# A change to a kernel

A Trainium2 kernel in Tile for eight cores. Each change is traced through the code before it is run; then its result is given, and at the end why.

## The inputs

From the reference program:

~~~python
D_MODEL = 2048
BATCH = 1
SEQ = 512
DEPTH = 1
GRID_W = 64
CTX_LEN = 256
MLA_HEADS = 8
MLA_NOPE = 128
MLA_ROPE = 64
MLA_QK_DIM = MLA_NOPE + MLA_ROPE
MLA_V = 128
MLA_Q_RANK = 512
MLA_KV_RANK = 256
NA_HEADS = 8
NA_HEAD_DIM = 128
NA_KH = 8
NA_KW = 16
MLA_OUT = MLA_HEADS * MLA_V
NA_WIDTH = NA_HEADS * NA_HEAD_DIM
MIX_WIDTH = MLA_OUT + NA_WIDTH
IN_MLA = MLA_Q_RANK + MLA_KV_RANK + MLA_ROPE
IN_WIDTH = IN_MLA + 3 * NA_WIDTH
N_EXPERTS = 16
EC_CAPACITY_FACTOR = 2
D_EXPERT = 1024
ROPE_THETA = 10000.0
EPS = 1e-6
Q_BLOCK = 128
N_MOD = 6
MLA_SCALE = MLA_QK_DIM ** -0.5
NA_SCALE = NA_HEAD_DIM ** -0.5
kernel_name = "hybrid_mla_natten_ec_moe_dit"
_drawn_inputs = setup_float32
def setup_float32(seed: int = 0) -> dict:
    key = jax.random.key(0)
    ks = jax.random.split(key, 32)
    f32 = jnp.float32
    D = D_MODEL
    def nrm(k, shape, scale):
        return jax.random.normal(k, shape, f32) * scale
    def gain(k, shape):
        return 1.0 + 0.02 * jax.random.normal(k, shape, f32)
    return {
        "x": nrm(ks[0], (BATCH, SEQ, D), 1.0),
        "c": nrm(ks[1], (BATCH, D), 1.0),
        "ctx": nrm(ks[2], (BATCH, CTX_LEN, D), 1.0),
        "c_ctx": nrm(ks[3], (D,), 1.0),
        "w_mod": nrm(ks[4], (DEPTH, D, N_MOD * D), 0.5 * D ** -0.5),
        "b_mod": nrm(ks[5], (DEPTH, N_MOD * D), 0.01),
        "g_norm1": gain(ks[6], (DEPTH, D)),
        "w_in": nrm(ks[7], (DEPTH, D, IN_WIDTH), D ** -0.5),
        "g_qa": gain(ks[8], (DEPTH, MLA_Q_RANK)),
        "w_qb": nrm(ks[9], (DEPTH, MLA_Q_RANK, MLA_HEADS * MLA_QK_DIM), MLA_Q_RANK ** -0.5),
        "g_kva": gain(ks[10], (DEPTH, MLA_KV_RANK)),
        "w_kvb": nrm(ks[11], (DEPTH, MLA_KV_RANK, MLA_HEADS * (MLA_NOPE + MLA_V)), MLA_KV_RANK ** -0.5),
        "g_q_mla": gain(ks[12], (DEPTH, MLA_QK_DIM)),
        "g_k_mla": gain(ks[13], (DEPTH, MLA_QK_DIM)),
        "g_q_na": gain(ks[14], (DEPTH, NA_HEAD_DIM)),
        "g_k_na": gain(ks[15], (DEPTH, NA_HEAD_DIM)),
        "rpb_na": nrm(ks[16], (DEPTH, NA_HEADS, 2 * NA_KH - 1, 2 * NA_KW - 1), 0.1),
        "g_out_mla": gain(ks[17], (DEPTH, MLA_OUT)),
        "g_out_na": gain(ks[18], (DEPTH, NA_WIDTH)),
        "w_out": nrm(ks[19], (DEPTH, MIX_WIDTH, D), MIX_WIDTH ** -0.5),
        "g_norm2": gain(ks[20], (DEPTH, D)),
        "w_router": nrm(ks[21], (DEPTH, D, N_EXPERTS), D ** -0.5),
        "w_gate": nrm(ks[22], (DEPTH, N_EXPERTS, D, D_EXPERT), D ** -0.5),
        "w_up": nrm(ks[23], (DEPTH, N_EXPERTS, D, D_EXPERT), D ** -0.5),
        "w_down": nrm(ks[24], (DEPTH, N_EXPERTS, D_EXPERT, D), D_EXPERT ** -0.5),
    }
def setup_float32(seed=0):
    import zlib
    import numpy as np
    out = dict(_drawn_inputs(seed))
    spreads = {}
    factors = {'b_mod': 3.359,
     'g_norm1': 8.0,
     'g_qa': 8.0,
     'g_kva': 8.0,
     'g_q_mla': 8.0,
     'g_k_mla': 8.0,
     'g_q_na': 8.0,
     'g_k_na': 8.0,
     'rpb_na': 8.0,
     'g_out_mla': 8.0,
     'g_out_na': 8.0,
     'g_norm2': 8.0}
    for name, (base, spread) in spreads.items():
        noise = np.random.default_rng([zlib.crc32(name.encode()), seed]).standard_normal(out[name].shape)
        drawn = base * np.exp(spread * noise) if base else spread * noise
        out[name] = __import__('jax').numpy.asarray(drawn.astype(out[name].dtype))
    for name, factor in factors.items():
        out[name] = (out[name] * factor).astype(out[name].dtype)
    return out
def setup_inputs():
    return {k: jnp.asarray(v).astype(jnp.bfloat16) for k, v in setup_float32(0).items()}
~~~

## The kernel

This version passes the check below. Parts that the changes do not touch are left out, as marked.

~~~python
import numpy as np
import ml_dtypes
import concourse.bass as bass
from concourse import mybir
BF = mybir.dt.bfloat16
H = mybir.dt.float16
F32 = mybir.dt.float32
A = mybir.AluOpType
AF = mybir.ActivationFunctionType
AX = mybir.AxisListType.X
EPS = 1e-6
ALL = ("core_a", "core_b", "hbm")
GRP = [list(range(8))]
def input_shard_spec():
    return {
        "w_qb": (None, None, ALL),
        "w_kvb": (None, None, ALL),
        "rpb_na": (None, ALL, None, None),
        "g_out_mla": (None, ALL),
        "g_out_na": (None, ALL),
        "w_out": (None, None, ALL),
        "g_norm2": (None, ALL),
# ... lines 23 to 26 left out
    }
def _tables():
    p = np.arange(128)
    inv = 10000.0 ** (-np.arange(16, dtype=np.float64) / 16)
# ... lines 31 to 35 left out
    ac = np.where(isrow, 0.0, c[None, :] * inv[f % 16][:, None])
    def ab(fn, sign):
        a = np.where(isrow, fn(ar) * sign, 0.0)
        b = np.where(isrow, 0.0, fn(ac) * sign)
        return np.concatenate([a, b], axis=1)
# ... lines 41 to 43 left out
    tq = np.where(quarter < 2, ab(np.cos, one), ab(np.sin, qs))
    tk1 = ab(np.cos, one)
    tk2 = ab(np.sin, np.where(quarter == 0, 1.0, -1.0))
# ... lines 47 to 49 left out
    col = 0
# ... lines 51 to 67 left out
class _Mem:
    SIZE = {BF: 2, H: 2, F32: 4}
    def __init__(self, pool, total):
        self.pool, self.holes, self.used = pool, [(0, total)], {}
    def alloc(self, shape, dt, name, top=False):
# ... lines 73 to 83 left out
        t = self.pool.tile(shape, dt, name=name, offset=off)
        self.used[t.tensor.name] = (off, off + n)
        return t
    def fits(self, n, spare=0):
        return any(b - a >= n for a, b in self.holes) and sum(b - a for a, b in self.holes) >= n + spare
    def free(self, *tiles):
        for t in tiles:
            self.holes.append(self.used.pop(t.tensor.name))
        self.holes.sort()
        out = []
        for a, b in self.holes:
            if out and out[-1][1] == a:
                out[-1] = (out[-1][0], b)
            else:
                out.append((a, b))
        self.holes = out
def kernel(tc, ins, outs):
    nc = tc.nc
    out = outs[0]
    rope_d, mask_d, selm_d = [nc.inline_tensor(a, name=n) for a, n in zip(_tables(), ("ropec", "maskc", "selmc"))]
    pid = nc.sync.partition_id()
    x, ctx, w_in, w_mod = ins["x"], ins["ctx"], ins["w_in"], ins["w_mod"]
    sync_dep = mybir.DependencyInfo(mybir.DependencyClass.Sync, mybir.DependencyReason.DATA)
    with tc.sbuf_pool(name="all", bufs=1, reuse_waits="tile") as G, tc.tile_pool(name="dram", bufs=1, space=bass.MemoryType.DRAM) as DR, tc.psum_pool(name="ps", bufs=1) as PS:
        mem = _Mem(G, 206 * 1024)
        gt, free = mem.alloc, mem.free
        def b1(dt=F32, n=512):
            return PS.tile([128, n], dt, name="b1", tag="b1", bufs=4)
        def b2(n=1024):
            return PS.tile([128, n], F32, name="b2", tag="b2", bufs=2)
        def after(ins_, dep):
            tc.add_manual_dep(ins_.ins, dep.ins.name, sync_dep, reason="order of the loads")
            return ins_
        line = []
        def queue(d):
            if len(line) >= 3:
                after(d, line[-3])
            line.append(d)
            return d
        every_mod = gt([128, 8, 8], F32, "every_mod")
        every_h = [gt([128, 8, 4, 96], H, f"every_h{q}") for q in range(4)]
        every_p = gt([128, 8, 768], H, "every_p")
        every_on = gt([128, 8, 260], F32, "every_on")
        every_om = gt([128, 8, 260], F32, "every_om")
# ... lines 128 to 134 left out
        nc.vector.memset(prmB[:], 0.0)
        bm = ins["b_mod"]
        nc.scalar.dma_start(out=prmA[0:16, :], in_=ins["c"][0, :].rearrange("(a b) -> a b", b=128))
        nc.scalar.dma_start(out=prmA[16:32, :], in_=ins["c_ctx"][:].rearrange("(a b) -> a b", b=128))
        nc.scalar.dma_start(out=prmA[36:52, :], in_=ins["g_norm1"][0, :].rearrange("(a b) -> a b", b=128))
        wq_s = gt([128, 4, 192], BF, "wq_s")
        wkv_s = gt([128, 2, 256], BF, "wkv_s")
        ropec = gt([128, 216], F32, "ropec_s")
        maskt = gt([128, 1280], BF, "maskt")
        nc.scalar.dma_start(out=wq_s[:], in_=ins["w_qb"][0].rearrange("(k p) c -> p k c", p=128))
        nc.scalar.dma_start(out=maskt[:], in_=mask_d[:, :])
        nc.scalar.dma_start(out=wkv_s[:], in_=ins["w_kvb"][0].rearrange("(k p) c -> p k c", p=128))
        nc.scalar.dma_start(out=ropec[:], in_=rope_d[:, :])
        xt = gt([96, 2048], BF, "xt")
        wm = [gt([128, 16, 256], BF, f"wm{ch}") for ch in range(2)]
        for ch in range(2):
            nc.sync.dma_start(out=prmA[32 + 2 * ch:34 + 2 * ch, :], in_=bm[0, bass.ds(pid * 256 + 2048 * ch, 256)].rearrange("(a b) -> a b", b=128))
        nc.sync.dma_start(out=xt[0:64, :], in_=x[0, bass.ds(pid * 64, 64), :])
        nc.sync.dma_start(out=xt[64:96, :], in_=ctx[0, bass.ds(pid * 32, 32), :])
        def load_mod(ch, t, k0, k1):
            return nc.sync.dma_start(out=t[:, k0:k1, :], in_=w_mod[0, 128 * k0:128 * k1, bass.ds(pid * 256 + 2048 * ch, 256)].rearrange("(k p) c -> p k c", p=128))
        for k in (0, 8):
            for ch in range(2):
                load_mod(ch, wm[ch], k, k + 8)
        wi = gt([128, 16, 512], BF, "wi")
        def load_wi(i):
            off = (0, 832, 832 + 1024, 832 + 2048)[i]
            return nc.sync.dma_start(out=wi[:, :, 128 * i:128 * i + 128], in_=w_in[0, :, bass.ds(pid * 128 + off, 128)].rearrange("(k p) c -> p k c", p=128))
# ... lines 163 to 173 left out
        padt = gt([15, 64], BF, "padt")
        nc.vector.memset(padt[:], 0.0)
        nc.sync.dma_start(out=padt[:, 16:47], in_=ins["rpb_na"][0, 0])
        padd = DR.tile([15, 64], BF, name="padd")
# ... lines 178 to 181 left out
        idh = gt([128, 128], H, "idh")
# ... lines 183 to 211 left out
        free(tid, tdx, tcol)
        def rsq(o, i, scale, eps, lbias, tmp):
            nc.scalar.activation(tmp, i, AF.Ln, bias=eps, scale=scale)
            nc.scalar.activation(o, tmp, AF.Exp, bias=lbias, scale=-0.5)
# ... lines 216 to 225 left out
        qa_c, kva_c = colB[:, 16:20], colB[:, 20:22]
        gqn, gkn, gqr, gkr, gqna, gkna, gom, gon = (colB[:, i:i + 1] for i in range(22, 30))
# ... lines 228 to 230 left out
        loaded = {}
        def prefetch(n, spare=0):
            for _ in range(n):
                if not pend or not mem.fits(8192, spare):
                    return
                nm, j, c = pend.pop(0)
                t = gt([128, 16, 256], BF, f"e_{nm}{j}{c}", top=True)
                if nm == "w_down":
                    v = t[:].rearrange("p k f -> p (k f)").rearrange("p (k f) -> p k f", k=8)
                    src = ins[nm][0, j, :, 512 * c:512 * c + 512].rearrange("(k p) f -> p k f", p=128)
                else:
                    v, src = t[:], ins[nm][0, j, :, 256 * c:256 * c + 256].rearrange("(k p) f -> p k f", p=128)
                n_ = v.shape[1] // 2
                for h_ in range(2):
                    queue(nc.sync.dma_start(out=v[:, n_ * h_:n_ * h_ + n_, :], in_=src[:, n_ * h_:n_ * h_ + n_, :]))
                loaded[nm, j, c] = (t, v)
        with tc.collective(replica_groups=GRP, shared_outs=[t[:] for t in shared], sems=len(shared)) as cc:
            sems = {t.tensor.name: s for t, s in zip(shared, cc.sems)}
            def bcast(dst, src, **kw):
                s = sems[dst.tensor.name]
                cc.remote_dma_broadcast_einops(dst[:], src, remote_sem=s, **kw)
                trig = cc.last_trigger
                cc.wait_inc(s, 16, acquire=[dst[:]])
                return trig
# ... lines 255 to 307 left out
            nc.vector.tensor_copy(colB[96:128, 24:26], colB[0:32, 24:26])
            free(prmB)
            def hl(k):
                return every_h[k // 4][:, :, k % 4, 0:64].rearrange("p r (b c) -> p b r c", c=16)
            def hc(k):
                return every_h[k // 4][:, :, k % 4, 64:96]
            bias3 = gt([128, 8, 48], BF, "bias3")
            pa = padd[:]
            for r in range(8):
                src = bass.AP(tensor=pa.tensor, offset=pa.offset + r * 64, ap=[[1, 16], [64, 8], [1, 48]])
                nc.sync.dma_start(out=bias3[16 * r:16 * r + 16, :, :], in_=src)
            pp, pk, pq = b2(768), b2(768), b1()
            def proj(dst, w0, k, with_ctx):
                nc.tensor.matmul(dst[:, 0:512].rearrange("p (b r c) -> p b r c", b=4, r=8), wi[:, k, w0:w0 + 128], hl(k), start=k == 0, stop=k == 15)
                if with_ctx:
                    nc.tensor.matmul(dst[:, 512:768].rearrange("p (r c) -> p r c", r=8), wi[:, k, w0:w0 + 128], hc(k), start=k == 0, stop=k == 15)
            for q in range(4):
                for k in range(4 * q, 4 * q + 4):
                    proj(pp, 0, k, True)
            p_own = gt([128, 768], H, "p_own")
            nc.vector.tensor_copy(p_own[:, 0:512], pp[:, 0:512])
            nc.scalar.copy(p_own[:, 512:768], pp[:, 512:768])
            t_p = bcast(every_p, p_own[:], repeat="R p f -> S p R f")
            wq = gt([128, 4, 256], H, "wq")
            wkv = gt([128, 2, 256], H, "wkv")
            for k in range(4):
                g = qa_c[:, k:k + 1]
                nc.vector.tensor_scalar(wq[:, k, 0:192], wq_s[:, k, :], g, None, A.mult)
                nc.vector.tensor_scalar(wq[:, k, 192:224], wq_s[:, k, 160:192], g, None, A.mult)
                nc.vector.tensor_scalar(wq[:, k, 224:256], wq_s[:, k, 128:160], g, None, A.mult)
            for k in range(2):
                nc.vector.tensor_scalar(wkv[:, k, :], wkv_s[:, k, :], kva_c[:, k:k + 1], None, A.mult)
            tq = gt([128, 512], F32, "tq")
            tk1 = gt([128, 512], F32, "tk1")
            tk2 = gt([128, 512], F32, "tk2")
            for i, (t, gcol) in enumerate(((tq, gqr), (tk1, gkr), (tk2, gkr))):
                o = 72 * i
                t4 = t[:].rearrange("p (b r c) -> p b r c", b=4, r=8)
                for b in range(4):
                    nc.vector.tensor_tensor(out=t4[:, b], in0=ropec[:, o:o + 8].unsqueeze(2).to_broadcast([128, 8, 16]), in1=ropec[:, o + 8 + 16 * b:o + 24 + 16 * b].unsqueeze(1).to_broadcast([128, 8, 16]), op=A.add)
                nc.vector.tensor_scalar(t[:], t[:], gcol, None, A.mult)
            gqk = gt([128, 1], F32, "gqk")
            nc.vector.tensor_tensor(out=gqk[:], in0=gqn, in1=gkn, op=A.mult)
            nab = gt([128, 1280], BF, "nab")
            col = 0
            for b in range(4):
                d0, d1 = (0 if b else 1), (3 if b < 3 else 2)
                n = (d1 - d0) * 128
                nc.vector.tensor_tensor(out=nab[:, col:col + n].rearrange("p (d r c) -> p d r c", r=8, c=16), in0=maskt[:, col:col + n].rearrange("p (d r c) -> p d r c", r=8, c=16), in1=bias3[:].rearrange("p r (d c) -> p d r c", c=16)[:, d0:d1], op=A.add)
                col += n
            free(wq_s, wkv_s, maskt, bias3, padt)
            def later_mod(chs):
                for ch in chs:
                    wm.append(gt([128, 16, 256], BF, f"wm{ch}"))
                    for k in (0, 8):
                        queue(after(load_mod(ch, wm[ch], k, k + 8), t_p))
            queue(after(load_wi(1), t_p))
            queue(after(load_wi(3), t_p))
            later_mod((2, 3))
            wo = gt([128, 16, 256], BF, "wo")
            wos = ins["w_out"][0].rearrange("(k p) c -> p k c", p=128)
            for k in (8, 0):
                queue(after(nc.sync.dma_start(out=wo[:, k:k + 8, :], in_=wos[:, k:k + 8, :]), t_p))
# ... lines 371 to 419 left out
            zku = gt([128, 768], F32, "zku")
            nc.vector.tensor_tensor(out=zku[:], in0=zk[:], in1=rkv[:], op=A.mult)
            sz = gt([128, 768], BF, "sz")
            nc.scalar.activation(sz[:], zku[:], AF.Square)
            ps1 = b2(768)
            for (u, v) in halves:
                nc.tensor.matmul(ps1[:, u:v], ones_b[0:64, :], spe[:, u:v], start=True, stop=False)
                nc.tensor.matmul(ps1[:, u:v], ones_b[:], sz[:, u:v], start=False, stop=True)
            qz = gt([128, 2, 512], F32, "qz")
            nc.vector.tensor_tensor(out=qz[:, 1, :], in0=zq[:, 512:1024], in1=tq[:], op=A.mult)
            nc.vector.tensor_scalar(qz[:, 0, :], zq[:, 0:512], gqk[:], None, A.mult)
            sq_ps = b1()
            nc.tensor.matmul(sq_ps[:], ones_b[:], szq[:, 0, :], start=True, stop=False)
            nc.tensor.matmul(sq_ps[:], ones_b[0:64, :], szq[0:64, 1, :], start=False, stop=True)
            scq = b1()
            for k in range(4):
                nc.tensor.matmul(scq[:], ones_b[:], sqp[:, k, :], start=k == 0, stop=k == 3)
            scq_s = gt([128, 512], F32, "scq_s")
            nc.scalar.activation(scq_s[:], scq[:], AF.Copy, scale=EPS * 192.0 / 512.0)
            nc.vector.tensor_tensor(out=scq_s[:], in0=scq_s[:], in1=sq_ps[:], op=A.add)
            rqm = gt([128, 512], F32, "rqm")
            rsq(rqm[:], scq_s[:], 1.0 / 192, eps2_c, ls192, lnq[:])
            rk_m = gt([128, 768], F32, "rk_m")
            rsq(rk_m[:], ps1[:], 1.0 / 192, eps_c, zero_c, lnt[:])
            qm = gt([128, 2, 512], H, "qm")
            km = gt([128, 2, 768], H, "km")
            kr = b2(768)
# ... lines 447 to 459 left out
            for t in range(6):
                for k in range(2):
                    nc.tensor.matmul(pvm[:, 128 * t:128 * t + 128], evp[:, 4 + k, 128 * t:128 * t + 128], wkv[:, k, 128:256], start=k == 0, stop=k == 1)
            vm = gt([128, 6, 128], H, "vm")
            nc.vector.tensor_tensor(out=vm[:], in0=pvm[:].rearrange("p (t d) -> p t d", t=6), in1=rv[:, 1, 0:6].unsqueeze(2).to_broadcast([128, 6, 128]), op=A.mult)
            for k in range(16):
                proj(pq, 128, k, False)
            vn = gt([128, 6, 128], H, "vn")
            qn_f = gt([128, 512], F32, "qn_f")
            nc.scalar.copy(qn_f[:], pq[:])
            pv = b2(768)
            for k in range(16):
                proj(pv, 384, k, True)
            vnT = gt([128, 768], H, "vnT")
            nc.scalar.copy(vnT[:], pv[:])
            tpv = b1(H, 1024)
            for t in range(6):
                nc.tensor.transpose(tpv[:, 128 * t:128 * t + 128], vnT[:, 128 * t:128 * t + 128], idh[:])
            nc.vector.tensor_copy(vn[:].rearrange("p t d -> p (t d)"), tpv[:, 0:768])
            free(vnT)
            nc.scalar.activation(sq[:, 0, 0:512], qn_f[:], AF.Square)
            qnT = gt([128, 512], H, "qnT")
            knT = gt([128, 768], H, "knT")
            rq = gt([128, 512], F32, "rq")
            rk = gt([128, 768], F32, "rk")
            ssq = b1()
            nc.tensor.matmul(ssq[:], ones_b[:], sq[:, 0, 0:512], start=True, stop=True)
            ssk = b2(768)
            for (u, v) in halves:
                nc.tensor.matmul(ssk[:, u:v], ones_b[:], sq[:, 1, u:v], start=True, stop=True)
            rsq(rq[:], ssq[:], 1.0 / 128, eps_c, ls128, lnt[:, 0:512])
            rsq(rk[:], ssk[:], 1.0 / 128, eps_c, zero_c, lnt[:])
            nc.vector.scalar_tensor_tensor(out=qnT[:], in0=qn_f[:], scalar=gqna, in1=rq[:], op0=A.mult, op1=A.mult)
            nc.vector.scalar_tensor_tensor(out=knT[:], in0=kn_f[:], scalar=gkna, in1=rk[:], op0=A.mult, op1=A.mult)
            free(wi, every_p, sqp, skv, spe, rkv, zku, rk_m, sz, kk, tk1, tk2, tq, wq, wkv, szq, scq_s, rqm, qz, lnq, rv, *every_h)
            later_mod((4, 5))
            scb = gt([128, 16, 64], H, "scb")
            nc.gpsimd.tensor_copy(scb[:], sc[:, 0:16].unsqueeze(2).to_broadcast([128, 16, 64]))
            def mod_late(pair, dsts):
                pb = b1(F32, 256)
                for h_, i in enumerate(pair):
                    nc.tensor.matmul(pb[64 * h_:64 * h_ + 64, :], ones_b[0:1, 0:64], rows[:, i, :], start=True, stop=False, skip_group_check=True)
                for k in range(16):
                    for h_, i in enumerate(pair):
                        nc.tensor.matmul(pb[64 * h_:64 * h_ + 64, :], scb[:, k, :], wm[2 + i][:, k, :], start=False, stop=k == 15, skip_group_check=True)
                for h_, (i, dst) in enumerate(zip(pair, dsts)):
                    src = pb[64 * h_:64 * h_ + 64, :]
                    if i == 2:
                        pg = b1(F32, 256)
                        nc.tensor.matmul(pg[:], ones_b[0:1, :], rows[:, 4, :], start=True, stop=True)
                        g2b = gt([128, 256], F32, "g2b")
                        nc.vector.tensor_copy(g2b[:], pg[:])
                        for o in range(2):
                            nc.vector.scalar_tensor_tensor(out=dst[64 * o:64 * o + 64, :], in0=src, scalar=1.0, in1=g2b[64 * h_:64 * h_ + 64, :], op0=A.add, op1=A.mult)
                        free(g2b)
                    else:
                        nc.vector.tensor_copy(dst[0:64, :], src)
                        nc.scalar.copy(dst[64:128, :], src)
            prefetch(30, 40000)
            st = gt([128, 8, 3], F32, "st")
            Pb = [gt([128, 768], H, f"P{i}") for i in range(3)]
            Pt = [gt([128, 768], H, f"Pt{i}") for i in range(3)]
            sob = gt([128, 512], BF, "so")
            turn = [0]
            def soft(i, S, P, n):
                nm, sm, ri = st[:, i, 0:1], st[:, i, 1:2], st[:, i, 2:3]
                nc.vector.tensor_reduce(out=nm, in_=S, axis=AX, op=A.max, negate=True)
                nc.scalar.activation(P[:, 0:n], S, AF.Exp, bias=nm, accum_out=sm)
                nc.vector.reciprocal(out=ri, in_=sm)
                nc.vector.tensor_scalar(P[:, 0:n], P[:, 0:n], ri, None, A.mult)
            def finish(oT, gcol, dstt, every):
                nc.scalar.activation(sob[:], oT[:], AF.Square)
                nc.vector.tensor_scalar(dstt[:, 0:256].bitcast(H), oT[:], gcol, None, A.mult)
                sp = b1(F32, 4)
                for b in range(4):
                    nc.tensor.matmul(sp[:, b:b + 1], sob[:, 128 * b:128 * b + 128], ones_b[:, 0:1], start=True, stop=True)
                nc.vector.tensor_copy(dstt[:, 256:260], sp[:])
                return bcast(every, dstt[:], repeat="R p f -> S p R f")
            def attend(i, S, l0, vals, oT, b):
                n = 768 - l0
                w = turn[0] % 3
                turn[0] += 1
                P, pts = Pb[w], Pt[w]
                soft(i, S[:, l0:768], P, n)
                nb = n // 128
                tp = b1(H, 1024)
                for j in range(nb):
                    nc.tensor.transpose(tp[:, 128 * j:128 * j + 128], P[:, 128 * j:128 * j + 128], idh[:])
                (nc.vector.tensor_copy if i % 2 else nc.scalar.copy)(pts[:, 0:n], tp[:, 0:n])
                for j in range(nb):
                    nc.tensor.matmul(oT[:, 128 * b:128 * b + 128], vals[j], pts[:, 128 * j:128 * j + 128], start=j == 0, stop=j == nb - 1)
            onT, omT = b1(), b1()
            on_s = gt([128, 260], F32, "on_s")
            om_s = gt([128, 260], F32, "om_s")
            col = 0
            for b in range(4):
                k0, k1 = max(b - 1, 0), min(b + 2, 4)
                n = (k1 - k0) * 128
                S = b2(768)
                l0 = 512 - n
                nc.tensor.matmul(S[:, l0:512], qnT[:, 128 * b:128 * b + 128], knT[:, 128 * k0:128 * k1], start=True, stop=False)
                nc.tensor.matmul(S[:, l0:512], flipb[:], nab[:, col:col + n], start=False, stop=True)
                nc.tensor.matmul(S[:, 512:768], qnT[:, 128 * b:128 * b + 128], knT[:, 512:768], start=True, stop=True)
                col += n
                attend(b, S, l0, [vn[:, kk_, :] for kk_ in list(range(k0, k1)) + [4, 5]], onT, b)
            t_on = finish(onT, gon, on_s, every_on)
            for b in range(4):
                S = b2(768)
                for (u, v) in halves:
                    for i in range(2):
                        nc.tensor.matmul(S[:, u:v], qm[:, i, 128 * b:128 * b + 128], km[:, i, u:v], start=i == 0, stop=i == 1)
                attend(4 + b, S, 0, [vm[:, j, :] for j in range(6)], omT, b)
            t_om = finish(omT, gom, om_s, every_om)
            mod_late((0, 2), (gate1, a2))
            mod_late((1, 3), (sh2, gate2))
            free(*wm[2:], scb, qnT, knT, vn, vm, qm, km, qn_f, kn_f, sq, rq, rk, lnt, nab, st, sob, *Pb, *Pt)
            prefetch(30, 34000)
            x1 = gt([128, 4, 256], F32, "x1")
            z = gt([128, 4, 256], H, "z")
# ... lines 579 to 591 left out
            for m in range(2):
                nc.tensor.transpose(tp2[:, 128 * m:128 * m + 128], sh2h[:, 128 * m:128 * m + 128], idh[:])
            nc.vector.tensor_copy(s2T[:].rearrange("p m t -> p (m t)"), tp2[:, 0:256])
            def inv(i, e):
                nc.vector.reduce_sum(out=rs[:, i, :], in_=e[:, :, 256:260].rearrange("p r b -> p b r"), axis=AX)
                rsq(rab[:, i, :], rs[:, i, :], 1.0 / 1024, eps_c, zero_c, rsl[:, i, :])
            def merge(i, e):
                res = []
                for b in range(4):
                    if b % 2 == 0:
                        p_ = b1()
                    o = p_[:, 256 * (b % 2):256 * (b % 2) + 256]
                    for k in range(8):
                        nc.tensor.matmul(o, e[:, k, 64 * b:64 * b + 64].bitcast(H), wo[:, 8 * i + k, :], start=k == 0, stop=k == 7)
                    res.append(o)
                return res
            inv(1, every_on)
            for b, pa in enumerate(merge(1, every_on)):
                nc.vector.scalar_tensor_tensor(out=tmp[:, b, :], in0=pa, scalar=rab[:, 1, b:b + 1], in1=gate1[:], op0=A.mult, op1=A.mult)
                nc.vector.tensor_tensor(out=tmp[:, b, :], in0=tmp[:, b, :], in1=x_own[:, b, :], op=A.add)
            inv(0, every_om)
            for b, pa in enumerate(merge(0, every_om)):
                nc.vector.scalar_tensor_tensor(out=x1[:, b, :], in0=pa, scalar=rab[:, 0, b:b + 1], in1=gate1[:], op0=A.mult, op1=A.mult)
                nc.vector.tensor_tensor(out=x1[:, b, :], in0=x1[:, b, :], in1=tmp[:, b, :], op=A.add)
                nc.vector.tensor_tensor(out=z[:, b, :], in0=x1[:, b, :], in1=a2[:], op=A.mult)
                nc.scalar.activation(x1q[:, b, :], x1[:, b, :], AF.Square, accum_out=lg[:, 64 + b:65 + b])
                tpz = b1(H, 1024)
                for m in range(2):
                    nc.tensor.transpose(tpz[:, 128 * m:128 * m + 128], z[:, b, 128 * m:128 * m + 128], idh[:])
                nc.scalar.copy(zT[:, :, 128 * b:128 * b + 128], tpz[:, 0:256].rearrange("p (m t) -> p m t", m=2))
            pl = b1(F32, 128)
            for b in range(4):
                for m in range(2):
# ... lines 625 to 667 left out
            for b in range(4):
                nc.gpsimd.tensor_scalar(h2f[:, b, :], z[:, b, :], r2[:, b:b + 1], None, A.mult)
                nc.gpsimd.tensor_tensor(out=h2[:, b, :], in0=h2f[:, b, :], in1=sh2[:], op=A.add)
            for b in range(4):
                nc.vector.tensor_tensor(out=Pm[:, b], in0=iotaE[:], in1=rank16[:, b, :].unsqueeze(1).to_broadcast([128, 64, 16]), op=A.is_equal)
            for m in range(2):
                for n in range(2):
                    px = b1()
                    for b in range(4):
                        nc.tensor.matmul(px[:], h2[:, b, 128 * m:128 * m + 128], Pm[:, b].rearrange("p s e -> p (s e)")[:, 512 * n:512 * n + 512], start=b == 0, stop=b == 3)
                    (nc.scalar.copy if n else nc.vector.tensor_copy)(xo[:, m, :].rearrange("p (e s) -> p s e", e=16)[:, 32 * n:32 * n + 32, :], px[:].rearrange("p (s e) -> p s e", e=16))
            t_x = bcast(xsT, xo[:], rearrange="R p m (S f) -> S p R m f")
            Po = gt([128, 4, 2, 64], F32, "Po")
            for b in range(4):
                nc.vector.tensor_tensor(out=Po[:, b], in0=iotaE[:, :, 0].unsqueeze(1).to_broadcast([128, 2, 64]), in1=rnk[:, b, :].unsqueeze(2).to_broadcast([128, 2, 64]), op=A.is_equal)
            pgs = b1(F32, 2)
            for b in range(4):
                nc.tensor.matmul(pgs[:], Po[:, b].rearrange("p j s -> p (j s)"), own[:, :, b], start=b == 0, stop=b == 3)
            gsl = gt([128, 1], F32, "gsl")
            for j in range(2):
                nc.vector.tensor_copy(gsl[64 * j:64 * j + 64, :], pgs[64 * j:64 * j + 64, j:j + 1])
            free(tot, lo, mx, own, ownt, rnk, junk, h2, h2f, xo, Po, thr, z, sh2, a2, gate1, x_own, selm, wr, rows, every_l, iotaE, flipb, ddh)
        Gm = gt([128, 8, 512], H, "Gm")
        y_all = gt([128, 8, 256], BF, "y_all")
        act = gt([128, 2, 8, 64], BF, "act")
        ysb = gt([128, 2048], BF, "ysb")
        fin = gt([128, 4, 256], BF, "fin")
        sgs = [gt([128, 2, 64], F32, f"sg{i}") for i in range(2)]
        prefetch(30)
        xk = xsT[:].rearrange("p r m f -> p (r m) f")
        for r in range(8):
            pg = b1(H, 1024)
            for b in range(4):
                for j in range(2):
                    nc.tensor.transpose(pg[64 * j:64 * j + 64, 128 * b:128 * b + 128], Pm[:, b, :, 2 * r + j], idh[:])
            (nc.scalar.copy if r % 2 else nc.vector.tensor_copy)(Gm[:, r, :], pg[:, 0:512])
        free(Pm)
        prefetch(30)
        for j in range(2):
            for c in range(4):
                ps = b1(F32, 256)
                pv4 = ps[:].rearrange("p (i t s) -> p i t s", i=2, t=2)
                for i, nm in enumerate(("w_gate", "w_up")):
                    w, wv = loaded[nm, j, c]
                    for t in range(2):
                        for k in range(16):
                            nc.tensor.matmul(pv4[:, i, t, :], wv[:, k, 128 * t:128 * t + 128], xk[:, k, 64 * j:64 * j + 64], start=k == 0, stop=k == 15)
                sg = sgs[c % 2]
                nc.scalar.activation(sg[:], pv4[:, 0], AF.Silu)
                nc.vector.tensor_tensor(out=act[:, j, 2 * c:2 * c + 2, :], in0=sg[:], in1=pv4[:, 1], op=A.mult)
                free(loaded["w_gate", j, c][0], loaded["w_up", j, c][0])
                prefetch(30, 18000)
        allf = [gt([128, 8, 256], BF, f"allf{b}") for b in range(4)]
        prefetch(30)
        with tc.collective(replica_groups=GRP, shared_outs=[t[:] for t in (y_all, *allf)], sems=5) as cc:
            py = [b2(), b2()]
            for c in range(4):
                o = py[c // 2][:, 512 * (c % 2):512 * (c % 2) + 512]
                for k in range(8):
                    for j in range(2):
                        nc.tensor.matmul(o[64 * j:64 * j + 64, :], act[:, j, k, :], loaded["w_down", j, c][1][:, k, :], start=k == 0, stop=k == 7, skip_group_check=True)
                nc.vector.tensor_scalar(ysb[:, 512 * c:512 * c + 512], o, gsl[:], None, A.mult)
            cc.remote_dma_broadcast_einops(y_all[:], ysb[:], remote_sem=cc.sems[0], rearrange="R p (S f) -> S p R f")
            cc.wait_inc(cc.sems[0], 16, acquire=[y_all[:]])
            for b in range(4):
                po = b1(F32, 256)
                for r in range(8):
                    nc.tensor.matmul(po[:], Gm[:, r, 128 * b:128 * b + 128], y_all[:, r, :], start=r == 0, stop=r == 7)
                nc.vector.tensor_tensor(out=po[:], in0=po[:], in1=gate2[:], op=A.mult)
                nc.vector.tensor_tensor(out=fin[:, b, :], in0=po[:], in1=x1[:, b, :], op=A.add)
                cc.remote_dma_broadcast_einops(allf[b][:], fin[:, b, :], remote_sem=cc.sems[1 + b], repeat="R p f -> S p R f")
                cc.wait_inc(cc.sems[1 + b], 16, acquire=[allf[b][:]])
            for b in range(4):
                (nc.sync if b % 2 else nc.scalar).dma_start(out=out[0].rearrange("(r b c) d -> b r c d", r=8, b=4)[b], in_=allf[b][:].rearrange("p s f -> p (s f)"))
~~~

## The check

Each version is built for the chip and then run in the instruction-level simulator with its race detector on. The run must end, and the outputs must be finite and agree with the reference within bounds. A version can fail by a data race, a semaphore race, a deadlock, NaN or inf, wrong values, a read of memory that it has not written, or a refusal by the build. The simulator fills memory that was never written with NaN and refuses most reads of bytes that still belong to an earlier tile. Tile gives a tile its slot at its first write; tiles of one tag take their slots in the order in which the code first writes them, while other ready work may be reordered; a deadlock over slots is found when the kernel is built.

## Change 1, to the kernel above

~~~diff
--- before.py
+++ after.py
@@ -108,7 +108,9 @@
         mem = _Mem(G, 206 * 1024)
         gt, free = mem.alloc, mem.free
         def b1(dt=F32, n=512):
-            return PS.tile([128, n], dt, name="b1", tag="b1", bufs=4)
+            return PS.tile([128, n], dt, name="b1", tag="b1", bufs=2)
+        def bl(dt=F32, n=512):
+            return PS.tile([128, n], dt, name="bl", tag="bl", bufs=2)
         def b2(n=1024):
             return PS.tile([128, n], F32, name="b2", tag="b2", bufs=2)
         def after(ins_, dep):
@@ -142,9 +144,9 @@
         ropec = gt([128, 216], F32, "ropec_s")
         maskt = gt([128, 1280], BF, "maskt")
         nc.scalar.dma_start(out=wq_s[:], in_=ins["w_qb"][0].rearrange("(k p) c -> p k c", p=128))
-        nc.scalar.dma_start(out=maskt[:], in_=mask_d[:, :])
-        nc.scalar.dma_start(out=wkv_s[:], in_=ins["w_kvb"][0].rearrange("(k p) c -> p k c", p=128))
-        nc.scalar.dma_start(out=ropec[:], in_=rope_d[:, :])
+        nc.gpsimd.dma_start(out=maskt[:], in_=mask_d[:, :])
+        nc.gpsimd.dma_start(out=wkv_s[:], in_=ins["w_kvb"][0].rearrange("(k p) c -> p k c", p=128))
+        nc.gpsimd.dma_start(out=ropec[:], in_=rope_d[:, :])
         xt = gt([96, 2048], BF, "xt")
         wm = [gt([128, 16, 256], BF, f"wm{ch}") for ch in range(2)]
         for ch in range(2):
@@ -316,7 +318,7 @@
             for r in range(8):
                 src = bass.AP(tensor=pa.tensor, offset=pa.offset + r * 64, ap=[[1, 16], [64, 8], [1, 48]])
                 nc.sync.dma_start(out=bias3[16 * r:16 * r + 16, :, :], in_=src)
-            pp, pk, pq = b2(768), b2(768), b1()
+            pp, pk, pq = b2(768), b2(768), bl()
             def proj(dst, w0, k, with_ctx):
                 nc.tensor.matmul(dst[:, 0:512].rearrange("p (b r c) -> p b r c", b=4, r=8), wi[:, k, w0:w0 + 128], hl(k), start=k == 0, stop=k == 15)
                 if with_ctx:
@@ -325,37 +327,38 @@
                 for k in range(4 * q, 4 * q + 4):
                     proj(pp, 0, k, True)
             p_own = gt([128, 768], H, "p_own")
-            nc.vector.tensor_copy(p_own[:, 0:512], pp[:, 0:512])
+            p_cp = nc.vector.tensor_copy(p_own[:, 0:512], pp[:, 0:512])
             nc.scalar.copy(p_own[:, 512:768], pp[:, 512:768])
             t_p = bcast(every_p, p_own[:], repeat="R p f -> S p R f")
-            wq = gt([128, 4, 256], H, "wq")
-            wkv = gt([128, 2, 256], H, "wkv")
-            for k in range(4):
-                g = qa_c[:, k:k + 1]
-                nc.vector.tensor_scalar(wq[:, k, 0:192], wq_s[:, k, :], g, None, A.mult)
-                nc.vector.tensor_scalar(wq[:, k, 192:224], wq_s[:, k, 160:192], g, None, A.mult)
-                nc.vector.tensor_scalar(wq[:, k, 224:256], wq_s[:, k, 128:160], g, None, A.mult)
-            for k in range(2):
-                nc.vector.tensor_scalar(wkv[:, k, :], wkv_s[:, k, :], kva_c[:, k:k + 1], None, A.mult)
-            tq = gt([128, 512], F32, "tq")
-            tk1 = gt([128, 512], F32, "tk1")
-            tk2 = gt([128, 512], F32, "tk2")
-            for i, (t, gcol) in enumerate(((tq, gqr), (tk1, gkr), (tk2, gkr))):
-                o = 72 * i
-                t4 = t[:].rearrange("p (b r c) -> p b r c", b=4, r=8)
+            with tc.issue_after(p_cp.ins):
+                wq = gt([128, 4, 256], H, "wq")
+                wkv = gt([128, 2, 256], H, "wkv")
+                for k in range(4):
+                    g = qa_c[:, k:k + 1]
+                    nc.vector.tensor_scalar(wq[:, k, 0:192], wq_s[:, k, :], g, None, A.mult)
+                    nc.vector.tensor_scalar(wq[:, k, 192:224], wq_s[:, k, 160:192], g, None, A.mult)
+                    nc.vector.tensor_scalar(wq[:, k, 224:256], wq_s[:, k, 128:160], g, None, A.mult)
+                for k in range(2):
+                    nc.vector.tensor_scalar(wkv[:, k, :], wkv_s[:, k, :], kva_c[:, k:k + 1], None, A.mult)
+                tq = gt([128, 512], F32, "tq")
+                tk1 = gt([128, 512], F32, "tk1")
+                tk2 = gt([128, 512], F32, "tk2")
+                for i, (t, gcol) in enumerate(((tq, gqr), (tk1, gkr), (tk2, gkr))):
+                    o = 72 * i
+                    t4 = t[:].rearrange("p (b r c) -> p b r c", b=4, r=8)
+                    for b in range(4):
+                        nc.vector.tensor_tensor(out=t4[:, b], in0=ropec[:, o:o + 8].unsqueeze(2).to_broadcast([128, 8, 16]), in1=ropec[:, o + 8 + 16 * b:o + 24 + 16 * b].unsqueeze(1).to_broadcast([128, 8, 16]), op=A.add)
+                    nc.vector.tensor_scalar(t[:], t[:], gcol, None, A.mult)
+                gqk = gt([128, 1], F32, "gqk")
+                nc.vector.tensor_tensor(out=gqk[:], in0=gqn, in1=gkn, op=A.mult)
+                nab = gt([128, 1280], BF, "nab")
+                col = 0
                 for b in range(4):
-                    nc.vector.tensor_tensor(out=t4[:, b], in0=ropec[:, o:o + 8].unsqueeze(2).to_broadcast([128, 8, 16]), in1=ropec[:, o + 8 + 16 * b:o + 24 + 16 * b].unsqueeze(1).to_broadcast([128, 8, 16]), op=A.add)
-                nc.vector.tensor_scalar(t[:], t[:], gcol, None, A.mult)
-            gqk = gt([128, 1], F32, "gqk")
-            nc.vector.tensor_tensor(out=gqk[:], in0=gqn, in1=gkn, op=A.mult)
-            nab = gt([128, 1280], BF, "nab")
-            col = 0
-            for b in range(4):
-                d0, d1 = (0 if b else 1), (3 if b < 3 else 2)
-                n = (d1 - d0) * 128
-                nc.vector.tensor_tensor(out=nab[:, col:col + n].rearrange("p (d r c) -> p d r c", r=8, c=16), in0=maskt[:, col:col + n].rearrange("p (d r c) -> p d r c", r=8, c=16), in1=bias3[:].rearrange("p r (d c) -> p d r c", c=16)[:, d0:d1], op=A.add)
-                col += n
-            free(wq_s, wkv_s, maskt, bias3, padt)
+                    d0, d1 = (0 if b else 1), (3 if b < 3 else 2)
+                    n = (d1 - d0) * 128
+                    nc.vector.tensor_tensor(out=nab[:, col:col + n].rearrange("p (d r c) -> p d r c", r=8, c=16), in0=maskt[:, col:col + n].rearrange("p (d r c) -> p d r c", r=8, c=16), in1=bias3[:].rearrange("p r (d c) -> p d r c", c=16)[:, d0:d1], op=A.add)
+                    col += n
+                free(wq_s, wkv_s, maskt, bias3, padt)
             def later_mod(chs):
                 for ch in chs:
                     wm.append(gt([128, 16, 256], BF, f"wm{ch}"))
@@ -428,10 +431,10 @@
             qz = gt([128, 2, 512], F32, "qz")
             nc.vector.tensor_tensor(out=qz[:, 1, :], in0=zq[:, 512:1024], in1=tq[:], op=A.mult)
             nc.vector.tensor_scalar(qz[:, 0, :], zq[:, 0:512], gqk[:], None, A.mult)
-            sq_ps = b1()
+            sq_ps = bl()
             nc.tensor.matmul(sq_ps[:], ones_b[:], szq[:, 0, :], start=True, stop=False)
             nc.tensor.matmul(sq_ps[:], ones_b[0:64, :], szq[0:64, 1, :], start=False, stop=True)
-            scq = b1()
+            scq = bl()
             for k in range(4):
                 nc.tensor.matmul(scq[:], ones_b[:], sqp[:, k, :], start=k == 0, stop=k == 3)
             scq_s = gt([128, 512], F32, "scq_s")
@@ -467,16 +470,6 @@
             vn = gt([128, 6, 128], H, "vn")
             qn_f = gt([128, 512], F32, "qn_f")
             nc.scalar.copy(qn_f[:], pq[:])
-            pv = b2(768)
-            for k in range(16):
-                proj(pv, 384, k, True)
-            vnT = gt([128, 768], H, "vnT")
-            nc.scalar.copy(vnT[:], pv[:])
-            tpv = b1(H, 1024)
-            for t in range(6):
-                nc.tensor.transpose(tpv[:, 128 * t:128 * t + 128], vnT[:, 128 * t:128 * t + 128], idh[:])
-            nc.vector.tensor_copy(vn[:].rearrange("p t d -> p (t d)"), tpv[:, 0:768])
-            free(vnT)
             nc.scalar.activation(sq[:, 0, 0:512], qn_f[:], AF.Square)
             qnT = gt([128, 512], H, "qnT")
             knT = gt([128, 768], H, "knT")
@@ -491,8 +484,6 @@
             rsq(rk[:], ssk[:], 1.0 / 128, eps_c, zero_c, lnt[:])
             nc.vector.scalar_tensor_tensor(out=qnT[:], in0=qn_f[:], scalar=gqna, in1=rq[:], op0=A.mult, op1=A.mult)
             nc.vector.scalar_tensor_tensor(out=knT[:], in0=kn_f[:], scalar=gkna, in1=rk[:], op0=A.mult, op1=A.mult)
-            free(wi, every_p, sqp, skv, spe, rkv, zku, rk_m, sz, kk, tk1, tk2, tq, wq, wkv, szq, scq_s, rqm, qz, lnq, rv, *every_h)
-            later_mod((4, 5))
             scb = gt([128, 16, 64], H, "scb")
             nc.gpsimd.tensor_copy(scb[:], sc[:, 0:16].unsqueeze(2).to_broadcast([128, 16, 64]))
             def mod_late(pair, dsts):
@@ -515,7 +506,9 @@
                     else:
                         nc.vector.tensor_copy(dst[0:64, :], src)
                         nc.scalar.copy(dst[64:128, :], src)
-            prefetch(30, 40000)
+            free(every_p, sqp, skv, spe, rkv, zku, rk_m, sz, kk, tk1, tk2, tq, wq, wkv, szq, scq_s, rqm, qz, lnq, rv)
+            later_mod((4, 5))
+            prefetch(30, 22000)
             st = gt([128, 8, 3], F32, "st")
             Pb = [gt([128, 768], H, f"P{i}") for i in range(3)]
             Pt = [gt([128, 768], H, f"Pt{i}") for i in range(3)]
@@ -548,10 +541,31 @@
                 (nc.vector.tensor_copy if i % 2 else nc.scalar.copy)(pts[:, 0:n], tp[:, 0:n])
                 for j in range(nb):
                     nc.tensor.matmul(oT[:, 128 * b:128 * b + 128], vals[j], pts[:, 128 * j:128 * j + 128], start=j == 0, stop=j == nb - 1)
-            onT, omT = b1(), b1()
+            omT = bl()
             on_s = gt([128, 260], F32, "on_s")
             om_s = gt([128, 260], F32, "om_s")
             col = 0
+            for b in range(4):
+                S = b2(768)
+                for (u, v) in halves:
+                    for i in range(2):
+                        nc.tensor.matmul(S[:, u:v], qm[:, i, 128 * b:128 * b + 128], km[:, i, u:v], start=i == 0, stop=i == 1)
+                attend(4 + b, S, 0, [vm[:, j, :] for j in range(6)], omT, b)
+            t_om = finish(omT, gom, om_s, every_om)
+            vnT = gt([128, 768], H, "vnT")
+            for u, v, f in ((0, 512, hl), (512, 768, hc)):
+                pv = bl(F32, v - u)
+                for k in range(16):
+                    o = pv[:].rearrange("p (b r c) -> p b r c", b=4, r=8) if u == 0 else pv[:].rearrange("p (r c) -> p r c", r=8)
+                    nc.tensor.matmul(o, wi[:, k, 384:512], f(k), start=k == 0, stop=k == 15)
+                nc.scalar.copy(vnT[:, u:v], pv[:])
+            tpv = b1(H, 1024)
+            for t in range(6):
+                nc.tensor.transpose(tpv[:, 128 * t:128 * t + 128], vnT[:, 128 * t:128 * t + 128], idh[:])
+            nc.vector.tensor_copy(vn[:].rearrange("p t d -> p (t d)"), tpv[:, 0:768])
+            free(vnT, wi, *every_h)
+            prefetch(30, 24000)
+            onT = bl()
             for b in range(4):
                 k0, k1 = max(b - 1, 0), min(b + 2, 4)
                 n = (k1 - k0) * 128
@@ -563,13 +577,6 @@
                 col += n
                 attend(b, S, l0, [vn[:, kk_, :] for kk_ in list(range(k0, k1)) + [4, 5]], onT, b)
             t_on = finish(onT, gon, on_s, every_on)
-            for b in range(4):
-                S = b2(768)
-                for (u, v) in halves:
-                    for i in range(2):
-                        nc.tensor.matmul(S[:, u:v], qm[:, i, 128 * b:128 * b + 128], km[:, i, u:v], start=i == 0, stop=i == 1)
-                attend(4 + b, S, 0, [vm[:, j, :] for j in range(6)], omT, b)
-            t_om = finish(omT, gom, om_s, every_om)
             mod_late((0, 2), (gate1, a2))
             mod_late((1, 3), (sh2, gate2))
             free(*wm[2:], scb, qnT, knT, vn, vm, qm, km, qn_f, kn_f, sq, rq, rk, lnt, nab, st, sob, *Pb, *Pt)
@@ -599,7 +606,7 @@
                 res = []
                 for b in range(4):
                     if b % 2 == 0:
-                        p_ = b1()
+                        p_ = (b1, bl)[i]()
                     o = p_[:, 256 * (b % 2):256 * (b % 2) + 256]
                     for k in range(8):
                         nc.tensor.matmul(o, e[:, k, 64 * b:64 * b + 64].bitcast(H), wo[:, 8 * i + k, :], start=k == 0, stop=k == 7)
@@ -615,7 +622,7 @@
                 nc.vector.tensor_tensor(out=x1[:, b, :], in0=x1[:, b, :], in1=tmp[:, b, :], op=A.add)
                 nc.vector.tensor_tensor(out=z[:, b, :], in0=x1[:, b, :], in1=a2[:], op=A.mult)
                 nc.scalar.activation(x1q[:, b, :], x1[:, b, :], AF.Square, accum_out=lg[:, 64 + b:65 + b])
-                tpz = b1(H, 1024)
+                tpz = b2()[:, 0:512].bitcast(H)
                 for m in range(2):
                     nc.tensor.transpose(tpz[:, 128 * m:128 * m + 128], z[:, b, 128 * m:128 * m + 128], idh[:])
                 nc.scalar.copy(zT[:, :, 128 * b:128 * b + 128], tpz[:, 0:256].rearrange("p (m t) -> p m t", m=2))
@@ -672,7 +679,7 @@
                 nc.vector.tensor_tensor(out=Pm[:, b], in0=iotaE[:], in1=rank16[:, b, :].unsqueeze(1).to_broadcast([128, 64, 16]), op=A.is_equal)
             for m in range(2):
                 for n in range(2):
-                    px = b1()
+                    px = (b1, bl)[n]()
                     for b in range(4):
                         nc.tensor.matmul(px[:], h2[:, b, 128 * m:128 * m + 128], Pm[:, b].rearrange("p s e -> p (s e)")[:, 512 * n:512 * n + 512], start=b == 0, stop=b == 3)
                     (nc.scalar.copy if n else nc.vector.tensor_copy)(xo[:, m, :].rearrange("p (e s) -> p s e", e=16)[:, 32 * n:32 * n + 32, :], px[:].rearrange("p (s e) -> p s e", e=16))
@@ -696,7 +703,7 @@
         prefetch(30)
         xk = xsT[:].rearrange("p r m f -> p (r m) f")
         for r in range(8):
-            pg = b1(H, 1024)
+            pg = (b1, bl)[r % 2](H, 1024)
             for b in range(4):
                 for j in range(2):
                     nc.tensor.transpose(pg[64 * j:64 * j + 64, 128 * b:128 * b + 128], Pm[:, b, :, 2 * r + j], idh[:])
@@ -705,7 +712,7 @@
         prefetch(30)
         for j in range(2):
             for c in range(4):
-                ps = b1(F32, 256)
+                ps = (b1, bl)[c % 2](F32, 256)
                 pv4 = ps[:].rearrange("p (i t s) -> p i t s", i=2, t=2)
                 for i, nm in enumerate(("w_gate", "w_up")):
                     w, wv = loaded[nm, j, c]
@@ -730,7 +737,7 @@
             cc.remote_dma_broadcast_einops(y_all[:], ysb[:], remote_sem=cc.sems[0], rearrange="R p (S f) -> S p R f")
             cc.wait_inc(cc.sems[0], 16, acquire=[y_all[:]])
             for b in range(4):
-                po = b1(F32, 256)
+                po = (b1, bl)[b % 2](F32, 256)
                 for r in range(8):
                     nc.tensor.matmul(po[:], Gm[:, r, 128 * b:128 * b + 128], y_all[:, r, :], start=r == 0, stop=r == 7)
                 nc.vector.tensor_tensor(out=po[:], in0=po[:], in1=gate2[:], op=A.mult)
~~~

### Trace

1. The hunks, in order.
 a. `b1` goes from `bufs=4` to `bufs=2`; a new tag `bl` has `bufs=2`.
 b. The loads of `maskt`, `wkv_s` and `ropec` move from `nc.scalar` to `nc.gpsimd`.
 c. `pq` becomes a `bl` tile.
 d. `p_cp` is named, and the weight and rope preparation is wrapped in `tc.issue_after(p_cp.ins)`.
 e. `sq_ps` and `scq` become `bl` tiles.
 f. The `pv`/`vnT`/`tpv` block leaves its place before the q/k norms.
 g. The large `free` loses `wi` and `*every_h`, and with `later_mod((4, 5))` moves below `scb` and `mod_late`; the spare becomes 22000.
 h. MLA attention comes first, then V as two `bl` tiles, then `free(vnT, wi, *every_h)`, `prefetch(30, 24000)`, and NA attention with `onT = bl()`.
 i. `merge` picks `(b1, bl)[i]`; `tpz` becomes a bitcast `b2` tile.
 j. `px`, `pg`, `ps` and `po` alternate between `b1` and `bl`.

2. PSUM size. A `b1` or `bl` slot is [128, 512] F32, or [128, 1024] H, which is 2048 bytes and one bank. A `b2` slot is 1024 F32, two banks. The total is 2 + 2 + 2·2 = 8 banks. The Trainium skill's PSUM page gives 8 banks per partition, so the pool fills PSUM exactly, as 4 + 4 did.

3. The DMA move. The three destinations are whole SBUF tiles, and the sources are DRAM with the same patterns. The DMA page lets GpSimd issue plain loads, and a cast would also be legal there. Their first readers are VectorE instructions (`wkv` from `wkv_s`, `t4` from `ropec`, `nab` from `maskt`), which Tile makes wait for the DMA. No hand-written semaphore is involved.

4. Does `issue_after` close a cycle? The wrapped VectorE instructions get an edge to `p_cp`, which reads `pp`. `pp` comes from `wi[:, k, 0:128]` and `every_h`. `p_cp` reads nothing that the block writes (`wq`, `wkv`, `tq`, `tk1`, `tk2`, `gqk`, `nab`), and the block's inputs are earlier loads and `colB`. The edges run one way. `p_cp.ins` has the form that `after` already uses on instructions. The re-indented block keeps its loop bounds: `for b in range(4)` with `t4`, then `nab` with `col` reset to 0.

5. First writes in tag `bl`. `pq` is created first, but the printed `proj(pq, 128, k, False)` comes after `sq_ps` and `scq` are written. So `sq_ps` takes slot 0, `scq` slot 1, and `pq` waits for slot 0. `scq` is read by the `AF.Copy` activation and `sq_ps` by the add into `scq_s`; neither needs `pq`. `pq` is then read by `nc.scalar.copy(qn_f[:], pq[:])` and leaves. The add has only one PSUM input, as the PSUM page requires.

6. Next in `bl`: `omT`, `pv` of 512, `pv` of 256, `onT`. `omT` takes the slot that `scq` left, and the first `pv` the slot that `pq` left. The second `pv` needs `omT` released. Its last readers are the `sob` activation and `tensor_scalar` in `finish`, both before V in the code. `onT` needs the first `pv` released, which `nc.scalar.copy(vnT[:, 0:512], ...)` does. No writer waits for a reader that comes later in its own chain.

7. `b1` with two slots, attention part. `attend` holds one tile, `tp`, read by the copy into `pts` in the same call. `finish` holds `sp`; `ssq` and `tpv` are held singly. `mod_late((0, 2), ...)` holds `pb` and then `pg`: two, and `pg` leaves at `tensor_copy(g2b[:], pg[:])`, after which `pb` is read. The second pair (1, 3) creates no `pg`. Two slots suffice.

8. `merge`. `merge(1)` fills both `bl` slots, read by the first loop. `merge(0)` creates two `b1` tiles, for b = 0 and b = 2. Would `tpz` starve? At b = 0 both `b1` slots are held, and the first is only released after b = 1 is read, which follows `z` and `tpz` of b = 0 in the code. In `b1` that would be tight, but `tpz` is now `b2()`, whose two slots alternate over b = 0..3 and are emptied by `nc.scalar.copy(zT...)`. 512 F32 columns bitcast to H give 1024, and the transposes write columns 0:128 and 128:256 of one bank. Output and input dtype are both H, and every run is even and aligned, so the PSUM page's paired 2-byte transpose writes land properly.

9. The tail. `px` holds one tile per (m, n), drained each time. `pg` for r = 0, 1, ..., 7 alternates tags, each copied into `Gm`. `ps` for c = 0..3 is read by Silu and the product before its tag returns. `po` for b = 0..3 is read into `fin`. None of these holds more than one slot per tag.

10. V from the moved block. For u = 0, `pv` is [128, 512] seen as (4, 8, 16), matching `hl(k)`. For u = 512 it is [128, 256] seen as (8, 32), matching `hc(k)`. The weights `wi[:, k, 384:512]` are those `proj(pv, 384, ...)` used, filled by `load_wi(3)`. Each group of 16 has `start` at k = 0 and its own bank, so neither clears the other's bits. `vnT[:, 0:512]` and `[512:768]` cover what the six transposes read.

11. Lifetimes. Are `wi` and `every_h` alive then? They are gone from the earlier `free` and appear in `free(vnT, wi, *every_h)` after the last V matmul. `vn` is written before NA attention reads `vn[:, kk_, :]`; MLA reads `vm`, `qm` and `km`, which are freed only at the end. Nothing in the early free list (`every_p`, `qz`, `rqm`, `tq` and so on) is read by a moved line. `kn_f`, `sq`, `lnt`, `rq` and `rk` stay.

12. Broadcast order. `t_om` now comes before `t_on`. `bcast` takes `sems[dst.tensor.name]`, one semaphore per destination, and each `wait_inc(s, 16)` acquires its own tile. The order is the same on all eight cores. `sob` is reused by both `finish` calls and ordered by Tile; `on_s` and `om_s` are distinct.

13. SBUF space. `scb` (2048 bytes) is now allocated before the large `free`, while `vnT` (1536) is no longer there. Then `later_mod((4, 5))` wants two holes of 8192 without the 16384 of `wi` and 24576 of `every_h`; the freed list still holds `every_p` at 12288 plus roughly 45 KB more. After the prefetch, `st` 96, `Pb` and `Pt` 9216, `sob` 1024, `on_s` and `om_s` 2080 and `vnT` 1536 make 13952, below 22000. After the second prefetch only `g2b` (1024) is needed, against 24000. The total before the free cannot be formed, since several allocations and the body of `alloc` are left out.

14. Left-out lines 255 to 307, 371 to 419, 447 to 459, 579 to 591 and 625 to 667 may hold `b1` tiles; whether three are ever live there cannot be read. No printed line shows it.

15. Weighing. The riskiest new access is the late read of `wi` and `every_h` for V; `free(vnT, wi, *every_h)` after those matmuls closes it. The tightest slot question is `tpz` under `merge(0)`, closed by `tpz = b2()[:, 0:512].bitcast(H)`. What remains is unseen `b1` use with two slots (a deadlock) and the unformed space total (a refusal). The forecast is that the version should pass.

Verdict before the run: it passes the check (chance of passing: 74 in 100).

### Result

The version passed the check.

## Why change 1 passed

A near version read memory that it had not written, or went out of bounds:

~~~text
concourse.bass_interp.WorkerFailure: Worker process crashed during simulation: 1 (exit code 1), 2 (exit code 1), 3 (exit code 1), 4 (exit code 1), 5 (exit code 1), 6 (exit code 1), 7 (exit code 1), 8 (exit code 1)
Worker 1 raised RuntimeError: Attempt to read data for sbuf tensor sq_504 (id: 74) accessed memory that's potentially conflicting with
- wm1_132 (line 84, id: 25)
(The other workers' errors are in this exception's `raised`, and on stderr.)
~~~

From that version to this one:

~~~diff
--- before.py
+++ after.py
@@ -471,4 +471,5 @@
             qn_f = gt([128, 512], F32, "qn_f")
             nc.scalar.copy(qn_f[:], pq[:])
+            nc.scalar.activation(sq[:, 0, 0:512], qn_f[:], AF.Square)
             qnT = gt([128, 512], H, "qnT")
             knT = gt([128, 768], H, "knT")
~~~

The easiest place to break is the cut of the V block. Directly below the removed `free(vnT)` stands `nc.scalar.activation(sq[:, 0, 0:512], qn_f[:], AF.Square)`, which belongs to the q norm and not to V. It is the printed writer of those 512 columns before `nc.tensor.matmul(ssq[:], ones_b[:], sq[:, 0, 0:512], start=True, stop=True)` reads them. In the passing version the line stays.

The near version differs only by lacking that line. Its run stops on a read of `sq_504` whose memory is "potentially conflicting with" `wm1_132`: with the writer gone, the bytes there still belong to an earlier tile. The message does not name the instruction; the reader is likely the `ssq` matmul. The deciding rule, from the check's text, is that most reads of bytes still belonging to an earlier tile are refused.

Three other risks close in the printed code. `tpz = b2()[:, 0:512].bitcast(H)` keeps `tpz` from waiting for a `b1` slot that `merge(0)` holds, and `free(vnT, wi, *every_h)` follows the last V matmul. With 2 + 2 + 4 banks PSUM is exactly full, against the skill page's 8 banks.

On a chip. No chip run of this version is shown, and a pass in the simulator leaves that open.

The trace in hindsight. The forecast was right. Steps 8, 10 and 11 carried it, but no step asked who writes `sq[:, 0, 0:512]` after the block above it went; step 11 says only that `sq` stays. Step 5 is false in "`pq` waits for slot 0": `scq` is read out first by the `AF.Copy` activation, and `sq_ps` only by the add that needs `scq_s`, so `scq`'s slot is the first free one; step 6's "the slot that `scq` left" falls with it, harmlessly. Step 6 also says too much in "The second `pv` needs `omT` released": the slot of the first `pv`, once copied into `vnT`, would serve as well, and `onT` likewise needs only one free slot. Step 13's "roughly 45 KB more" is a guess: the shapes of `sqp`, `skv`, `spe`, `rkv`, `kk`, `szq`, `lnq` and `rv` are left out, and the printed remainder adds to 25088 bytes. The pass settles the doubts of steps 13 and 14: space sufficed and two `b1` slots did not deadlock.

To carry over. When a block is cut out and moved, check each line at the edges of the cut for a write that a later unmoved read needs, such as the square beside the V block here.
